# A change to a kernel

A Trainium2 kernel in raw Bass. Each change is traced through the code before it is run; then its result is given, and at the end why.

## The inputs

From the reference program:

~~~python
D_MODEL = 1024
BATCH = 1
SEQ = 256
DEPTH = 2
HEAD_DIM = 64
ATTN_SCALE = HEAD_DIM ** -0.5
SWA_HEADS = D_MODEL // 128
SWA_KV_HEADS = SWA_HEADS // 4
SWA_GROUP = SWA_HEADS // SWA_KV_HEADS
SWA_WINDOW = 128
SWA_BLOCK = 128
SC_WIDTH = D_MODEL // 2
SC_KSIZE = 3
MOBA_HEADS = D_MODEL // 128
MOBA_BLOCK = 256
MOBA_TOPK = 3
MOBA_QCHUNK = 32
N_ALIBI_HEADS = SWA_HEADS + MOBA_HEADS
FFN_HIDDEN = -(-8 * D_MODEL // (3 * 256)) * 256
ALPHA = (2 * DEPTH) ** 0.25
BETA = (8 * DEPTH) ** -0.25
LN_EPS = 1e-5
A_Q = SWA_HEADS * HEAD_DIM
A_KV = SWA_KV_HEADS * HEAD_DIM
C_QKV = MOBA_HEADS * HEAD_DIM
PROJ_SIZES = (A_Q, A_KV, A_KV,
              SC_WIDTH, SC_WIDTH, SC_WIDTH,
              C_QKV, C_QKV, C_QKV,
              D_MODEL, D_MODEL, D_MODEL)
PROJ_SPLITS = tuple(int(s) for s in np.cumsum(PROJ_SIZES)[:-1])
PROJ_WIDTH = int(sum(PROJ_SIZES))
CTX_LEN = 256
GRID_W = 64
EPS = 1e-6
HALF = 0.5
D_FF = 2816
N_ADA = 9
CONV_CH = 384
CONV_K = 31
N_HEADS = 8
def setup_inputs(seed=0):
    out = dict(first_inputs(seed))
    for name, value in second_inputs(seed + 1).items():
        if name != "x":
            out[name + "_2"] = value
    return out
def setup_inputs(seed=0):
    import zlib
    import numpy as np
    out = dict(_drawn_inputs(seed))
    spreads = {}
    factors = {'attn_sinks': 8.0,
     'ctx_2': 4.66,
     'g_ffn1_2': 8.0,
     'g_mix_2': 8.0,
     'b_dw_2': 32.433,
     'ln_g_conv_2': 46.503,
     'ln_b_conv_2': 51.507,
     'b_pw_conv_2': 32.049,
     'g_qnorm_2': 8.0,
     'w_uq_2': 2.749,
     'g_kvnorm_2': 8.0,
     'b_fourier_2': 31.445,
     'b_bgate_2': 24.105,
     'g_ffn2_2': 8.0,
     'g_final_2': 7.764}
    for name, (base, spread) in spreads.items():
        noise = np.random.default_rng([zlib.crc32(name.encode()), seed]).standard_normal(out[name].shape)
        drawn = base * np.exp(spread * noise) if base else spread * noise
        out[name] = jnp.asarray(drawn.astype(out[name].dtype))
    for name, factor in factors.items():
        out[name] = (out[name] * factor).astype(out[name].dtype)
    return out
~~~

## The kernel

This version passes the check below. Parts that the changes do not touch are left out, as marked.

~~~python
from contextlib import ExitStack
import numpy as np
import concourse.bass as bass
from concourse import mybir
ALU = mybir.AluOpType
ACT = mybir.ActivationFunctionType
F32 = mybir.dt.float32
F32R = mybir.dt.float32r
AX_X = mybir.AxisListType.X
P = 128
L = 2
D = 1024
DT = D // P
S = 256
QT = S // P
HD = 64
H = 8
FF = 2816
FT = FF // P
# ... lines 20 to 44 left out
SLOPES = [2.0 ** (-8.0 * (i + 1.0) / (2 * H)) for i in range(2 * H)]
ADA_TILES = L * NADA * DT
BESIDE = {"up00": 1, "up01": 2, "up02": 2, "up10": 1, "up11": 1, "up12": 1, "fup100": 1, "fdown100": 1, "fup101": 4,
          "fdown101": 3, "fup102": 4, "fup200": 3, "fdown200": 4, "fup201": 4, "fup202": 4, "fup110": 4, "fdown110": 4,
          "fup111": 4, "fup112": 3}
ALTERNATE = 2
# ... lines 51 to 56 stand in the diff
       [(j, LATENT) for j in range(9, 16)]]
LATENTS_IN = [EARLY + 5, 10]
class Follow:
    def __init__(self, sum_, root, inverse, spread, tiles):
        self.sum, self.root, self.inverse, self.spread, self.tiles = sum_, root, inverse, spread, tiles
DOWN = Follow(1, 2, 1, 2, {2: [0], 3: [1, 2], 4: [3], 5: [4, 5], 6: [6], 7: [7]})
# ... lines 63 to 66 left out
def stages():
# ... lines 68 to 72 left out
    for l in range(L):
        out.append((f"qkv{l}", [8] * 18))
        out.append((f"bbb{l}", [8] * 12))
        out.append((f"gate{l}", [8] * 24))
        out.append((f"merge{l}", [4] * 24))
# ... lines 78 to 89 left out
def passes():
    order = []
    for name, units in stages():
# ... lines 93 to 95 left out
        elif name in ("fdown102", "bout0", "fdown202"):
            order += [(name + "c", every), (name, every)]
        elif name == "fdown112":
            order += [(name, every), (name + "c", every)]
        elif name[:2] == "kv":
            keys_, values = [every[j] for j in KEYS], every[4:]
        elif name in ("q0", "q1"):
            l, n = name[1], FIRST_QUERIES[int(name[1])]
            order += [("kvk" + l, keys_), ("qa" + l, every[:n]), ("kvv" + l, values), ("qb" + l, every[n:])]
        elif name[:3] == "mix":
            order.append((name, [every[j] for j, _ in MIX[int(name[3])]]))
        elif name == "fup100":
            order.append((name + "c", every))
            up = every
        elif name == "fdown100":
# ... lines 111 to 114 left out
class Plan:
    def __init__(self):
        self.start, self.count, self.kt, self.offset = {}, {}, [], []
        size, place, at = {}, {}, 0
# ... lines 119 to 122 left out
        for name, units in passes():
            self.start[name], self.count[name] = len(self.kt), len(units)
            for unit in units:
                self.kt.append(size[unit])
                self.offset.append(place[unit])
        self.units = len(self.kt)
        self.ada, at, loads = {}, 0, [0] * 4
# ... lines 130 to 138 left out
    def ada_iterations(self, tiles):
        return sum(e < tiles for e in self.ada_end) + 1
# ... lines 141 to 149 left out
    def wait(self, k=0):
        self.n += k
        self.eng.wait_ge(self.sem, self.n + self.per * self.it)
    def enter(self, it, per):
        self.it, self.per, self.at = it, per, self.n
# ... lines 155 to 168 left out
        self.first = FIRST_QUERIES[l]
# ... lines 170 to 191 left out
    out, at = {}, 0
# ... lines 193 to 206 left out
def program(nc, xT, ctxT, w_stream, w_ada, c_d, par1_d, par2_d, cst0_d, cst1_d, cst2_d, dft_d, out):
    plan = Plan()
    U = plan.start
    T2 = 2 * S
    with ExitStack() as ctx:
# ... lines 212 to 251 left out
        qa = sb(one, "qa", [P, 4, S])
        ka = sb(one, "ka", [P, S])
        va = sb(one, "va", [P, QT, P])
        sb(one, "unused", [P, 2 * S])
        lg = sb(one, "lg", [P, 2 * H, S])
# ... lines 257 to 261 left out
        vc = sb(one, "vc", [P, QT, 4 * P])
# ... lines 263 to 265 left out
        gates = [gates_a[:, :, 0:S], gates_b[:, :, 0:S], gates_c[:, :, :]]
        qc, kc = queries[:, 4:8, 0:S], keys[:, 4:8, 0:S]
        def y1(t, n=1):
            at = (slice(None), slice(t, t + n) if n > 1 else t, slice(S, T2)) if t < DT else \
                (slice(None), t - DT, slice(0, S))
            return yhi[at], ylo[at]
        logits = lg[:, :, :].rearrange("p a b -> p (a b)")
# ... lines 273 to 292 left out
        banks = [ctx.enter_context(nc.psum_tensor(f"bank{b}", [P, 512], F32)) for b in range(SLOTS)]
# ... lines 294 to 309 left out
        def in_group(i, first, n=GROUP):
# ... lines 311 to 329 left out
        s_split = sem("act_split_ready")
# ... lines 331 to 335 left out
        s_ahi = sem("act_high_ready")
# ... lines 337 to 376 left out
        def after(u):
            return s_free[u % SLOTS], plan.freed(u) + 1
# ... lines 379 to 432 left out
        def _(pool):
# ... lines 434 to 461 left out
            def merge_pairs(l):
                for m in range(DT):
                    at = MERGE_ROWS * (m % 2)
                    pool.wait_ge(*after(U[f"merge{l}"] + 3 * m))
                    pool.wait_ge(*after(U[f"merge{l}"] + 3 * m + 1))
                    nc.gpsimd.tensor_tensor(lg[:, at, :], lg[:, at, :], lg[:, at + 1, :], ALU.add).then_inc(s_paired, 1)
            pool.wait_ge(s_used, SLOTS)
            pool.dma_start(cs[:, :, :], c_d.rearrange("p (s d) -> p s d", s=2)).then_inc(s_c, 16)
            for name, (first, per, _, _) in plan.ada.items():
# ... lines 471 to 475 left out
                if name in free:
                    stage, j = free[name]
                    pool.wait_ge(*after(U[stage] + j))
# ... lines 479 to 505 left out
                elif plan.count[name] > SLOTS:
# ... lines 507 to 520 left out
        def _(act):
            val, stat, turned, head, applied = (Tally(act, s) for s in (s_val, s_stat, s_turned, s_head, s_applied))
            sc = nc.scalar
            def high(u, it=0, per=0):
# ... lines 525 to 530 left out
                sc.copy(whi[:, u % SLOTS, 0:n], raw[:, u % SLOTS, 0:n]).then_inc(s_high, 1)
            def stream(u0, n, per, evac, tallies=(), then=None, ahead=False):
                iters = n // per
                if then is not None:
                    for j in range(n):
                        if ahead:
                            high(u0 + j + AHEAD)
                        evac(j % per, j // per)
                        if not ahead:
                            high(u0 + j + AHEAD)
                        then(j)
                    return
                def body(i):
                    for j in range(per):
                        if ahead:
                            high(u0 + j + AHEAD, i, per)
                        evac(j, i)
                        if not ahead:
                            high(u0 + j + AHEAD, i, per)
                repeat(act, iters - 1, body, tallies)
                for j in range(per):
                    if ahead:
                        high(u0 + n - per + j + AHEAD)
                    evac(j, iters - 1)
                    if not ahead:
                        high(u0 + n - per + j + AHEAD)
            def done(u0, j, i, per):
                act.wait_ge(s_used, u0 + j + per * i + 1)
            def bank(u0, j):
                return banks[(u0 + j) % SLOTS]
# ... lines 561 to 565 left out
            for m in range(DT):
                if m % 2 == 0:
                    act.wait_ge(s_x[m // 2], 16)
                sc.copy(x1hi[:, m, :], x1[:, m, :]).then_inc(s_ahi, 1)
# ... lines 570 to 584 left out
            def turned1(k):
                turned.wait(1)
                sc.copy(pt1[:, k % 2, 0:TRI], banks[6 + k % 2][:, 0:TRI]).then_inc(s_pt, 1)
            def high1(g, half):
                head.wait(1)
                j = 2 * (g % 2) + half
                sc.copy(y1((0, 8)[g // 2] + j)[0], banks[2 + half][:, 0:S]).then_inc(s_ahi, 1)
            def attend1(i):
# ... lines 593 to 597 left out
                if i == CONV_HIGH_AT:
                    val.wait(1)
                    sc.copy(y1hi[:, 4:8, :], bbb[:, 8:12, :]).then_inc(s_ahi, 1)
                for g, k in in_group(i, 5):
                    exp1(g, k)
            def hidden(name, c0, c1, sg, hid, ht, then=None, tile=0):
                u0 = U[name]
                sc.preload_act_table(ACT.Silu)
                def evac(j, i):
                    k = j // 2
                    if j % 2 == 0:
                        done(u0, j, i, 4)
                        sc.activation(sg(k)[:, c0:c1], bank(u0, j)[:, c0:c1], ACT.Silu).then_inc(read(u0, j), 1)
                    else:
                        act.wait_ge(*after_at(u0, j, i, 4))
                        sc.copy(ht[:, 2 * i + (tile + k), c0:c1], hid(k)[:, c0:c1]).then_inc(s_ahi, 1)
                stream(u0, plan.count[name], 4, evac, then=then, ahead=True)
            def squares1(m):
                val.wait(1)
                sc.activation(lg[:, m:m + 2, :], x1[:, m:m + 2, :], ACT.Square).then_inc(s_nsq, 1)
# ... lines 618 to 620 left out
            def beside_norm1(u0):
                def then(j):
                    if j == 4:
                        for m in (0, 2):
                            val.wait(1)
                            sc.activation(lg[:, m:m + 2, :], x1[:, m:m + 2, :], ACT.Square).then_inc(s_hsq, 1)
                        val.wait(1)
                    if j > 4:
                        act.wait_ge(*after(u0 + j))
                    if j >= 4:
                        sc.activation(lg[:, j, :], x1[:, j, :], ACT.Square).then_inc(s_hsq if j < 7 else s_lastsq, 1)
                return then
            def norm1(name, g, b):
                sc.preload_act_table(ACT.Sqrt)
                stream(U[name], 8, 4, lambda j, i: None, then=beside_norm1(U[name]))
# ... lines 636 to 641 left out
                for m in range(DT):
# ... lines 643 to 645 left out
                    sc.activation(x1hi[:, m, :], lg[:, m, :], ACT.Identity, bias=bm, scale=gm).then_inc(s_nhi, 1)
                    if m % 2:
                        for n in (m - 1, m):
                            sc.activation(x1[:, n, :], lg[:, n, :], ACT.Identity, bias=b[:, n:n + 1],
                                          scale=g[:, n:n + 1]).then_inc(s_ahi, 1)
            def half_square(s, m, u0=None):
                if u0 is not None:
                    act.wait_ge(*after(u0 + m))
# ... lines 654 to 665 left out
            def late_shifts(l, which, s, tiles):
                waiting = []
                def then(j):
                    while waiting:
                        half_shift(l, which, s, waiting.pop(0))
                    waiting.extend(tiles.get(j, ()))
# ... lines 672 to 674 left out
            def to_second(j):
# ... lines 676 to 684 left out
                if j in (7, 8):
                    for m in range(4 * (j - 7), 4 * (j - 6)):
                        if m % 2 == 0:
                            val.wait(1)
                        sc.activation(h[:, m, S:T2], lg[:, m, :], ACT.Identity, bias=b[:, m:m + 1],
# ... lines 690 to 692 left out
                    for m in range(4 * (j - 9), 4 * (j - 8)):
                        half_square(1, m)
                if j == 13:
                    half_root(1, 2)
                    sc.preload_act_table(ACT.Silu)
            def beside_shift(c):
# ... lines 699 to 705 stand in the diff
                    done(u0, j, 0, 0)
# ... lines 707 to 715 stand in the diff
                u1 = U[f"bbb{l}"]
                if l == 0:
                    act.wait_ge(s_const, 6 * 16)
                    act.wait_ge(s_c, 16)
                    sc.activation(cs[:, :, :], cs[:, :, :], ACT.Silu).then_inc(s_aval, 1)
                sc.preload_act_table(ACT.Exp)
                for i in range(BESIDE_UNITS):
                    high(u1 + i + AHEAD)
                    done(u1, i, 0, 0)
                    to = bbb[:, i, :] if i < 12 else gates[(i - 12) // DT][:, (i - 12) % DT, :]
                    sc.copy(to, pair(u1, i)[:, 0:S]).then_inc(read(u1, i), 1)
                    attend1(i)
                attend1(BESIDE_UNITS)
                sc.preload_act_table(ACT.Sigmoid)
# ... lines 730 to 737 stand in the diff
                def evac_m(j):
                    if j % 3 == 0 and j:
                        merged(j // 3 - 1)
                    if j in (4, 7, 10):
                        gate_rows(1, (j - 4) // 3)
                    if j == 23:
                        merged(DT - 1)
                um = U[f"merge{l}"]
                for j in range(24):
                    if j < 23:
# ... lines 748 to 753 stand in the diff
                    if l == L - 1 and c == 1:
                        sc.preload_act_table(ACT.Sqrt)
                        half_root(0, 0)
                    hidden(f"up{l}{c}", 0, S, lambda k: lg[:, k, :], lambda k: lg[:, 2 + k, :], y1hi,
                           beside_shift(2) if l == L - 1 and c == 2 else None)
                    if l == L - 1 and c == 0:
# ... lines 760 to 762 left out
                        stream(U[f"down{l}{c}"], 8, 4, lambda j, i: None, then=beside_squares)
                    elif l == L - 1 and c == 1:
                        stream(U[f"down{l}{c}"], 8, 4, lambda j, i: None, then=beside_shift(1))
                    elif l < L - 1 and c == len(CHUNKS) - 1:
                        norm1(f"down{l}{c}", p1("ln2_g", l, DT), p1("ln2_b", l, DT))
                    else:
                        stream(U[f"down{l}{c}"], 8, 4, lambda j, i: None)
            def square(m, c0, u0):
                act.wait_ge(*after(u0 + m))
                sc.activation(big1[:, m, c0:T2], h[:, m, c0:T2], ACT.Square).then_inc(s_nsq, 1)
            def update(u0, c0):
# ... lines 774 to 776 left out
                stream(u0, 8, 4, evac)
# ... lines 778 to 794 left out
            def follow(l, which, s, f, before, silu=False):
# ... lines 796 to 805 left out
                shifts = late_shifts(l, which, s, f.tiles)
                return then
            def seam(one_, other, s, l, which):
                sc.preload_act_table(ACT.Sqrt)
                stream(U[one_], 8, 4, lambda j, i: None, then=lambda j: half_square(s, j - 1, U[one_]) if j else None)
# ... lines 811 to 815 left out
                stream(U[other], 8, 4, lambda j, i: None, then=then)
            def ffn2(l, f, which, before):
                up, down = f"fup{f}{l}", f"fdown{f}{l}"
                if l == 0 and f == "1":
                    hidden2("fup100c", 0, S, to_second)
                    stream(U["fdown100c"], 8, 4, lambda j, i: None,
                           then=late_shifts(0, 0, 1, AT_CHANGE))
                    hidden2("fup100", S, T2)
                elif before:
# ... lines 825 to 829 left out
                stream(U[down + "0"], 8, 4, lambda j, i: None)
                hidden2(up + "1", 0 if before is not None else S, T2)
                stream(U[down + "1"], 8, 4, lambda j, i: None)
                hidden2(up + "2", 0 if before is not None else S, T2)
            def query(l, j, from_):
                c0, u = S if l == L - 1 else 0, query_unit(l, j)
                done(u, 0, 0, 0)
                sc.copy(big1[0:QK, j, c0:T2], from_[0:QK, c0:T2])
                sc.copy(swapped[l][j // 2][:, j % 2 * S:(j % 2 + 1) * S], from_[QK:P, S:T2]).then_inc(read(u, 0), 1)
            def values(l, first):
                u0 = U[f"kvv{l}"]
                for j in range(first, first + 2):
# ... lines 842 to 846 left out
                    sc.copy(vt[:, t:t + 2, first * P:(first + 2) * P],
                            bank(u0, j)[:, :].rearrange("p (t c) -> p t c", t=2)).then_inc(read(u0, j), 1)
            def attention2(l):
# ... lines 850 to 858 left out
                def turned2(n):
                    nk = (heads.at(n)[1] + 1) * S
                    turned.wait(1)
                    sc.copy(pp[:, 2 + n % 2, 0:nk], banks[6 + n % 2][:, 0:nk]).then_inc(s_pt, 1)
# ... lines 863 to 874 left out
                for n in range(N + 1):
# ... lines 876 to 884 left out
                    if heads.closes(n):
                        head.wait(1)
                        j = n // (2 * heads.per) - 1
                        sc.copy(yhi[:, j, c0:T2], banks[2][:, c0:T2]).then_inc(s_ahi, 1)
# ... lines 889 to 910 left out
            for l in range(L):
# ... lines 912 to 921 left out
                for at, (j, (ca, cb)) in enumerate(MIX[l]):
                    high(u0 + at + AHEAD)
                    done(u0, at, 0, 0)
                    src = bank(u0, at)[:, ca:cb]
                    if j == 2:
                        ins = sc.copy(vt[HD:QK, 3, ca:cb], src[HD:QK, :])
                        if cb == T2:
                            ins = sc.copy(big1[HD:QK, 2, 0:S], bank(u0, at)[QK:P, S:T2])
                        ins.then_inc(read(u0, at), 1)
                    elif 9 <= j < 12:
                        sc.activation(acc[:, j - 9, ca:cb], src, ACT.Sigmoid).then_inc(read(u0, at), 1)
                    else:
                        to = (big1[:, j, ca:cb] if j < 2 else vt[:, j - 3, ca:cb] if j < 6 else
                              big2[:, 4 + j - 6, ca:cb] if j < 9 else big2[:, j - 12, ca:cb])
                        sc.copy(to, src).then_inc(read(u0, at), 1)
                    then(at)
                    at -= LATENTS_IN[l]
                    if at == 0:
                        act.wait_ge(*after(u0 + LATENTS_IN[l]))
# ... lines 941 to 951 left out
                    if at == 4:
                        val.wait(1)
                        for m in range(KVT):
                            val.wait(1)
                            sc.copy(yhi[:, m, :], big1[:, m, :]).then_inc(s_ahi, 1)
                    if at == 5:
                        for m in range(QLT):
                            val.wait(1)
                            sc.copy(yhi[:, (2, 3, 8)[m], c0:T2], vt[:, m, c0:T2]).then_inc(s_ahi, 1)
                N = FG * (2 - c0 // S)
                u0 = U[f"kvk{l}"]
                def channels(n):
                    stat.wait(1)
                    sc.copy(big1[:, 2 + n % 2, :], banks[4 + n % 2][:, :]).then_inc(s_aop, 1)
                def transformed(n):
                    g, s = n % FG, n // FG + c0 // S
                    head.wait(1)
                    sc.copy(yhi[:, 4 + g, s * S:(s + 1) * S], banks[6 + n % 2][:, 0:S]).then_inc(s_ahi, 1)
                def key(at):
# ... lines 971 to 973 left out
                    sc.copy(big2[0:HD, 2 * j, :], bank(u0, at)[0:HD, :])
                    sc.copy(big2[0:HD, 2 * j + 1, :], bank(u0, at)[HD:P, :]).then_inc(read(u0, at), 1)
# ... lines 976 to 991 left out
                def evac_g2(j, i):
                    if j % 2 == 0:
                        br, m = (1, 0)[j % 4 // 2], 2 * i + j // 4
                        done(u3, j, i, 8)
                        sc.activation(pp[:, j // 2, c0:T2], bank(u3, j)[:, c0:T2], ACT.Sigmoid,
                                      bias=bg[:, bass.ds(br * DT + m, 1)]).then_inc(read(u3, j), 1)
                def sent_high(m):
                    val.wait(1)
                    sc.copy(mixed(m, 0)[:, c0:T2], big1[:, m, c0:T2]).then_inc(s_ahi, 1)
# ... lines 1001 to 1017 left out
        def _(dve):
# ... lines 1019 to 1028 left out
            def stream(u0, n, per, evac, tallies=(), then=None, ahead=False, late=lambda j, i: None):
                iters = n // per
                if then is not None:
                    for j in range(n):
                        evac(j % per, j // per)
                        low(u0 + j + AHEAD)
                        late(j % per, j // per)
                        then(j)
                    return
                def body(i):
                    for j in range(per):
                        if ahead:
                            low(u0 + j + AHEAD, i, per)
                        evac(j, i)
                        if not ahead:
                            low(u0 + j + AHEAD, i, per)
                        late(j, i)
                repeat(dve, iters - 1, body, tallies)
                for j in range(per):
                    if ahead:
                        low(u0 + n - per + j + AHEAD)
                    evac(j, iters - 1)
                    if not ahead:
                        low(u0 + n - per + j + AHEAD)
                    late(j, iters - 1)
            def done(u0, j, i, per):
                dve.wait_ge(s_used, u0 + j + per * i + 1)
            def bank(u0, j):
                return banks[(u0 + j) % SLOTS]
            def read(u0, j):
                return s_free[(u0 + j) % SLOTS]
            def rest(dst, src, hi):
                ve.tensor_tensor(dst, src, hi.bitcast(F32), ALU.subtract).then_inc(s_split, 1)
# ... lines 1062 to 1161 left out
            def short_conv(l, part):
                if part == 0:
                    dve.wait_ge(*after(U[f"bbb{l}"] + 11))
# ... lines 1165 to 1183 left out
            def hidden(name, c0, c1, sg, hid, hi, lo, then=None, tile=0):
# ... lines 1185 to 1202 left out
                stream(u0, plan.count[name], 4, evac, [(ahi, 2)], then, late=late)
            def diagonal(dst, value, n):
                ve.tensor_tensor(dst.rearrange("p (t c) -> p t c", t=n), ident.unsqueeze(1).to_broadcast([P, n, P]),
# ... lines 1206 to 1211 left out
            def variance1(m):
# ... lines 1213 to 1216 left out
                chained(ve.tensor_tensor(lg[:, 0:2, :], lg[:, 0:2, :], lg[:, m:m + 2, :], ALU.add))
                if m == DT - 2:
                    ve.tensor_tensor(lg[:, 0, :], lg[:, 0, :], lg[:, 1, :], ALU.add).then_inc(s_dop, 1)
# ... lines 1220 to 1223 left out
            def scaled1():
                mean.wait(1)
                for m in range(0, DT, 2):
                    ve.tensor_tensor(lg[:, m:m + 2, :], x1[:, m:m + 2, :],
# ... lines 1228 to 1231 left out
            def norm1(name, first):
                u0 = U[name]
                half = -1.0 / (D // 2)
                def evac(r, i):
# ... lines 1236 to 1239 left out
                    if first:
                        ins = ve.scalar_tensor_tensor(x1[:, j, :], x1[:, j, :], ALPHA, bank(u0, j)[:, 0:S],
                                                      ALU.mult, ALU.add)
                    else:
                        ins = ve.tensor_tensor(x1[:, j, :], x1[:, j, :], bank(u0, j)[:, 0:S], ALU.add)
                    ins.then_inc(read(u0, j), 1)
                    if j in (1, 2, 3, 5, 6):
                        dve.wait_ge(*after(u0 + j))
# ... lines 1248 to 1254 left out
                def then(j):
                    if j == 4:
                        mean.wait(1)
                        dve.wait_ge(*after(u0 + 4))
# ... lines 1259 to 1277 left out
                for m in range(0, DT, 2):
# ... lines 1279 to 1281 left out
                    ve.tensor_tensor(lg[:, m:m + 2, :], x1[:, m:m + 2, :],
# ... lines 1283 to 1342 left out
            def half_tiles(l, which, s, at, rms):
                made = []
                def then(j):
                    tiles = at.get(j, ())
                    if 0 in tiles:
                        mean.wait(1)
                    for m in tiles:
# ... lines 1350 to 1352 left out
                    made.extend(tiles)
                    if DT - 1 in tiles:
# ... lines 1355 to 1357 left out
            def follow(l, which, s, f):
                tiles = half_tiles(l, which, s, f.tiles, banks[4 + QT * s])
                def then(j):
                    if j == f.inverse:
                        half_inverse(s)
                    tiles(j)
                return then
            def residual1(u0, first, last=True, then=None):
                def evac(j, i):
                    done(u0, j, i, 4)
                    m = 4 * i + j
                    if first:
                        ins = ve.scalar_tensor_tensor(x1[:, m, :], x1[:, m, :], ALPHA, bank(u0, j)[:, 0:S],
                                                      ALU.mult, ALU.add)
                    else:
                        ins = ve.tensor_tensor(x1[:, m, :], x1[:, m, :], bank(u0, j)[:, 0:S], ALU.add)
                    ins.then_inc(read(u0, j), 1)
                    if last and m:
                        dve.wait_ge(*after(u0 + m))
# ... lines 1377 to 1383 left out
                stream(u0, 8, 4, evac, then=then)
# ... lines 1385 to 1397 left out
            for l in range(L):
                for u in range(U[f"qkv{l}"], U[f"qkv{l}"] + 18):
# ... lines 1400 to 1407 left out
                u0 = U[f"merge{l}"]
                def merged_rest(m):
                    ahi.wait(1)
                    rest(x1lo[:, m, :], lg[:, MERGE_ROWS * (m % 2) + 3, :], x1hi[:, m, :])
                def evac_m(j):
                    br, m = j % 3, j // 3
                    at = MERGE_ROWS * (m % 2)
# ... lines 1415 to 1421 stand in the diff
                    if br == 2:
                        dve.wait_ge(*after(u0 + j))
                        dve.wait_ge(s_paired, DT * l + m + 1)
                        ve.tensor_tensor(lg[:, at + 3, :], lg[:, at, :], lg[:, at + 2, :], ALU.add).then_inc(s_val, 1)
                        if m == DT - 2:
                            low(u0 + 21 + AHEAD)
# ... lines 1428 to 1436 left out
                for c, n in enumerate(CHUNKS):
                    if l == L - 1 and c == 1:
                        half_inverse(0)
                    hidden(f"up{l}{c}", 0, S, lambda k: lg[:, k, :], lambda k: lg[:, 2 + k, :], y1hi, y1lo,
# ... lines 1441 to 1487 left out
            def update(name, c0, end, gate, c1=None, then=None):
                u0 = U[name]
                def evac(j, i):
                    done(u0, j, i, 4)
                    m = 4 * i + j
                    for s in range(c0 // S, end // S):
                        cols = slice(s * S, (s + 1) * S)
                        ins = ve.scalar_tensor_tensor(h[:, m, cols], bank(u0, j)[:, cols], gate(m, s), h[:, m, cols],
# ... lines 1496 to 1503 left out
                stream(u0, 8, 4, evac, then=then)
# ... lines 1505 to 1523 left out
            def ffn2(l, f, which, split):
# ... lines 1525 to 1531 left out
                elif split:
# ... lines 1533 to 1541 left out
                hidden2(up + "1", 0 if split else S, T2)
                update(down + "1", 0 if split else S, T2, gate_of(f))
                hidden2(up + "2", 0 if split else S, T2)
# ... lines 1545 to 1565 left out
            def rope(l, j):
                if j % 2:
                    bcast = lambda t: t.unsqueeze(1).to_broadcast([ROPE, 2, S])
                    dve.wait_ge(*after(query_unit(l, j)))
# ... lines 1570 to 1574 left out
            def attention2(l, conv):
# ... lines 1576 to 1591 left out
                def branch4(k):
                    if k % 2:
                        m = k // 2
                        dve.wait_ge(*after(u4 + k - 1))
# ... lines 1596 to 1644 left out
            for l in range(L):
# ... lines 1646 to 1661 left out
                for at, (j, (ca, cb)) in enumerate(MIX[l]):
                    low(u0 + at + AHEAD)
                    if 9 <= j < 12 and cb == T2:
                        m = j - 9
                        dve.wait_ge(*after(u0 + at))
# ... lines 1667 to 1673 left out
                    if at == 1:
                        dve.wait_ge(*after(u0 + [EARLY + 2, 10][l]))
# ... lines 1676 to 1721 left out
                def evac_m2(j, i):
                    if j % 2 == 0:
                        return
                    br, m = (1, 0)[j % 4 // 2], 2 * i + j // 4
# ... lines 1726 to 1756 left out
        def _(pe):
            te = nc.tensor
            split, sq, dop, aop, prob, pt, hlow, hsum, lastsq, nhi = (
                Tally(pe, s) for s in (s_split, s_sq, s_dop, s_aop, s_prob, s_pt, s_hlow, s_hsum, s_lastsq, s_nhi))
            def two_units(u, hi, lo, c0, c1, late=8, from_=split):
# ... lines 1762 to 1784 left out
            def two_units_normed(u, hi, lo, c0, c1):
# ... lines 1786 to 1790 left out
                for k in range(n + 2):
# ... lines 1792 to 1798 left out
                    if k >= 2:
                        split.wait(1)
# ... lines 1801 to 1812 left out
            def to_second(j):
                if j == 0:
                    spread(banks[6][:, 0:S], xsum)
                if j == 5:
                    by_token(lg[:, 0, :], 0, QT)
# ... lines 1818 to 1826 left out
            def unit(u0, j, i, per, hi, lo, c0, c1, paired=False, fresh=False):
                u = u0 + j
                pe.wait_ge(s_low, u + 1 + per * i)
                if paired:
                    pe.wait_ge(*after(u - 2))
                elif plan.freed(u):
                    pe.wait_ge(s_free[u % SLOTS], plan.freed(u) + per // SLOTS * i)
                for a in range(c0, c1, S):
                    cols = slice(a, a + S)
                    out_ = banks[u % (2 if paired else SLOTS)][:, cols]
                    for k in range(plan.kt[u]):
                        if fresh and a == c0:
                            split.wait(1)
                        w = slice(k * P, (k + 1) * P)
                        te.matmul(out_, whi[:, u % SLOTS, w], hi(k)[:, cols], start=k == 0, stop=False)
                        te.matmul(out_, whi[:, u % SLOTS, w], lo(k)[:, cols], start=False, stop=False)
                        ins = te.matmul(out_, wlo[:, u % SLOTS, w], hi(k)[:, cols], start=False,
                                        stop=k == plan.kt[u] - 1)
                ins.then_inc(s_used, 1)
# ... lines 1846 to 1862 left out
            def stream(u0, n, per, hi, lo, c0, c1, ready=False, late=8, from_=split, normed=False):
                iters = n // per
                first = 0
                if ready:
                    if normed:
                        two_units_normed(u0, lambda k: hi(0, k), lambda k: lo(0, k), c0, c1)
                    else:
                        two_units(u0, lambda k: hi(0, k), lambda k: lo(0, k), c0, c1, late, from_)
                    for j in range(2, per):
                        unit(u0, j, 0, 0, lambda k: hi(j, k), lambda k: lo(j, k), c0, c1)
                    first = 1
                def body(i):
                    for j in range(per):
                        unit(u0 + first * per, j, i, per, lambda k: hi(j, k), lambda k: lo(j, k), c0, c1)
                repeat(pe, iters - first, body, [])
            tile = lambda t: (lambda j, k: t[:, k, :])
            x1h, x1l = tile(x1hi), tile(x1lo)
            def scores1(l, g, k):
# ... lines 1881 to 1885 left out
                q, keys = (qa, ka[:, :]) if kind == "a" else (qc, kc[:, hh // 2, :])
# ... lines 1887 to 1896 left out
            def outputs1(g, k):
# ... lines 1898 to 1900 left out
                if g and k % 2 == 0:
                    split.wait(2 if (g, k) == (3, 2) else 1)
                c, v = (hh // 4, va) if kind == "a" else (hh, vc)
# ... lines 1904 to 1917 left out
            def each(name, hi, lo, c0, c1, then, from_=None, late=8):
# ... lines 1919 to 1924 left out
                for j in range(first, plan.count[name]):
                    unit(u0, j, 0, 0, lambda k: hi(j, k), lambda k: lo(j, k), c0, c1)
                    then(j)
            def norm1(name, hi, lo):
                each(name, hi, lo, 0, S, lambda j: spread(banks[6][:, 0:S], xsum) if j == 4 else None, split, 1)
                dop.wait(1)
                pe.wait_ge(*after(U[name] + 7))
# ... lines 1932 to 1938 left out
                for t in range(QT):
                    rows, out_ = slice(t * P, (t + 1) * P), banks[4 + t][:, 0:1]
                    te.matmul(out_, lg[:, 0, rows], ones[:, 0:1], start=True, stop=False)
                    ins = te.matmul(out_, lg[:, 7, rows], ones[:, 0:1], start=False, stop=True)
# ... lines 1943 to 1946 left out
            for l in range(L):
                u0 = U[f"qkv{l}"]
                hi_, lo_ = (lambda k: x1hi[:, k, :]), (lambda k: x1lo[:, k, :])
                if l == 0:
                    two_units(u0, hi_, lo_, 0, S, late=4)
                else:
                    two_units_normed(u0, hi_, lo_, 0, S)
# ... lines 1954 to 1960 stand in the diff
                        unit(u0, j, 0, 0, hi_, lo_, 0, S)
# ... lines 1962 to 1977 stand in the diff
                    if l == L - 1 and c == 1:
                        spread(banks[4][:, 0:S], rs2[:, 0:S])
                    if l < L - 1 and c == len(CHUNKS) - 1:
                        norm1(f"down{l}{c}", tile(y1hi), tile(y1lo))
                        continue
                    stream(U[f"down{l}{c}"], 8, 4, tile(y1hi), tile(y1lo), 0, S, ready=True, late=1)
# ... lines 1984 to 1998 left out
            def seam(one_, other, s, hi, lo, late):
                each(one_, hi, lo, s * S, (s + 1) * S, lambda j: None, split, late)
                each(other, hi, lo, (1 - s) * S, (2 - s) * S, follow(s, DOWN))
            y2h, y2l = tile(yhi), tile(ylo)
            def ffn2(l, f, split_):
                up, down, c0 = f"fup{f}{l}", f"fdown{f}{l}", 0 if split_ else S
                n = 2 * CHUNKS2[0]
                if l == 0 and f == "1":
                    hlow.wait(DT)
                    each("fup100c", u2h, u2l, 0, S, to_second)
                    for j in range(8):
                        unit(U["fdown100c"], j, 0, 0, lambda k: yhi[:, k, :], lambda k: ylo[:, k, :], 0, S,
                             fresh=j == 0)
                    stream(U["fup100"], n, 4, u2h, u2l, S, T2, ready=True, from_=hlow)
                    stream(U["fdown100"], 8, 4, y2h, y2l, S, T2, ready=True, late=1)
                elif split_:
                    each(up + "0c", u2h, u2l, 0, S, follow(1, UP), hlow)
                    stream(U[up + "0l"], EARLY, 4, u2h, u2l, S, T2, ready=True, from_=hlow)
                    split.wait(EARLY // 2)
                    stream(U[up + "0"], n - EARLY, 4, u2h, u2l, 0, T2)
                    stream(U[down + "0"], 8, 4, y2h, y2l, 0, T2, ready=True, late=1)
                else:
                    stream(U[up + "0"], n, 4, u2h, u2l, S, T2, ready=True)
                    stream(U[down + "0"], 8, 4, y2h, y2l, S, T2, ready=True, late=1)
                stream(U[up + "1"], 2 * CHUNKS2[1], 4, u2h, u2l, c0, T2)
                stream(U[down + "1"], 8, 4, y2h, y2l, c0, T2, ready=True, late=1)
                stream(U[up + "2"], 2 * CHUNKS2[2], 4, u2h, u2l, c0, T2)
            def query(l, j, paired):
                qt_ = [2, 3, 8]
                unit(query_unit(l, j), 0, 0, 0, lambda k: yhi[:, qt_[k], :], lambda k: ylo[:, qt_[k], :],
# ... lines 2029 to 2031 left out
            def attention2(l):
# ... lines 2033 to 2048 left out
                def outputs(n):
# ... lines 2050 to 2052 left out
                    if heads.closes(n):
                        split.wait(1)
# ... lines 2055 to 2060 left out
                def unit4(k):
                    gate = k % 2 == 0
                    unit(u4, k, 0, 0, lambda t: uhi[:, t, :] if gate else yhi[:, FG + t, :],
                         lambda t: ulo[:, t, :] if gate else ylo[:, FG + t, :], c0, T2, True)
                pe.wait_ge(s_kcopy, 16 * (l + 1))
                pe.wait_ge(*after(U[f"qa{l}"] + FIRST_QUERIES[l] - 1))
# ... lines 2067 to 2069 left out
                for n in range(N + 1):
                    if n < N:
                        turn_(n)
                    if n == 1:
                        pe.wait_ge(*after(U[f"kvv{l}"] + 3))
# ... lines 2075 to 2093 left out
                split.wait(1)
# ... lines 2095 to 2097 left out
            for l in range(L):
# ... lines 2099 to 2109 left out
                while at < len(MIX[l]):
# ... lines 2111 to 2114 left out
                    else:
                        unit(u0, at, 0, 0, lambda k: uhi[:, k, :], lambda k: ulo[:, k, :], ca, cb)
# ... lines 2117 to 2124 left out
                pe.wait_ge(*after(u0 + units - 1))
# ... lines 2126 to 2134 left out
                def transformed(n):
                    aop.wait(1)
                    if n > 1:
                        split.wait(QLT + 1 if n == 2 else 1)
# ... lines 2139 to 2146 left out
                def key(at):
                    if at == 0:
                        split.wait(KVT)
                    unit(u0, at, 0, 0, lambda k: yhi[:, k, :], lambda k: ylo[:, k, :], 0, T2)
# ... lines 2151 to 2160 left out
                split.wait(2)
                values(l, 0)
                attention2(l)
                pe.wait_ge(*after(U[f"bm{l}"] - 2))
                def rows(part):
                    def at(j, k):
                        if j == 1 and part == 0 and k == 0:
                            pe.wait_ge(*after(U[f"bm{l}"] - 1))
# ... lines 2169 to 2174 left out
                stream(U[f"bm{l}"], 4 * DT, 8, rows(0), rows(1), c0, T2)
                sent_h, sent_l = (lambda j, k: mixed(k, 0)), (lambda j, k: mixed(k, 1))
                if last:
                    stream(U["bout1"], 8, 4, sent_h, sent_l, S, T2, ready=True, late=1)
                    norm2(S)
                    ffn2(l, "2", False)
                    stream(U["fdown212"], 8, 4, y2h, y2l, S, T2, ready=True, late=1)
# ... lines 2182 to 2186 left out
def tiles(w, cols=P):
    k, n = w.shape
    return np.ascontiguousarray(w.reshape(k // P, P, n // cols, cols).transpose(2, 1, 0, 3)).reshape(n // cols, -1)
def by_feature(v):
    return np.moveaxis(v.reshape(v.shape[:-1] + (v.shape[-1] // P, P)), -1, 0).reshape(P, -1)
SWAP = np.arange(ROPE) ^ (ROPE // 4)
def weight_stream(a):
    out = []
# ... lines 2195 to 2201 stand in the diff
        out += swiglu_units(a["w_ffn_gate"][l], a["w_ffn_up"][l], a["w_ffn_down"][l], CHUNKS)
    for l in range(L):
        for f in "12":
            if f == "2":
                w = a["w_in_2"][l]
                kr = w[:, 1408:1440]
                out += [tiles(w[:, 1152:1408]), tiles(np.concatenate([kr, kr, kr, kr[:, SWAP]], 1)),
                        tiles(w[:, 768:1152]), tiles(w[:, 0:768]), tiles(w[:, 1440:1952])]
                kv = a["w_ukv_2"][l].reshape(-1, H, 2, HD)
                out += [tiles(kv[:, :, 0].reshape(-1, H * HD)), tiles(kv[:, :, 1].reshape(-1, H * HD))]
                q = a["w_uq_2"][l].reshape(-1, H, QK)
                out.append(tiles(np.concatenate([q, q[:, :, HD + SWAP]], 2).reshape(-1, H * P)))
                g = tiles(a["w_bgate_2"][l])
                br = [tiles(a[x][l]) for x in ("w_pw_conv_2", "w_o_mla_2", "w_fourier_2")]
                out += [y for m in range(DT) for y in (g[2 * DT + m], br[2][m])]
                out += [y for m in range(DT) for b in (1, 0) for y in (g[b * DT + m], br[b][m])]
                out.append(tiles(a["w_out_2"][l]))
# ... lines 2219 to 2221 left out
def swiglu_units(gate, up, down, chunks):
    own = np.stack([tiles(gate), tiles(up)], 1).reshape(2 * FT, -1)
    out, t = [], 0
    for n in chunks:
        out += [own[2 * t:2 * (t + n)], tiles(down[t * P:(t + n) * P])]
# ... lines 2227 to 2281 left out
~~~

## The check

Each version is built for the chip and then run in the instruction-level simulator with its race detector on. The run must end, and the outputs must be finite and agree with the reference within bounds. A version can fail by a data race, a semaphore race, a deadlock, NaN or inf, wrong values, a read of memory that it has not written, or a refusal by the build. The simulator fills memory that was never written with NaN and refuses most reads of bytes that still belong to an earlier tile.

## Change 1, to the kernel above

~~~diff
--- before.py
+++ after.py
@@ -51,6 +51,7 @@
 MERGE_ROWS = 4
 KEYS = (2, 3, 0, 1)
 FIRST_QUERIES = (2, 4)
+VALUES_AT = 6
 CTX, LATENT, BOTH = (0, S), (S, 2 * S), (0, 2 * S)
 MIX = [[(j, CTX) for j in range(EARLY)] + [(j, LATENT) for j in range(EARLY)] + [(j, BOTH) for j in range(EARLY, 16)],
        [(j, LATENT) for j in (0, 1, 3, 4, 5, 6, 7, 8)] + [(0, CTX), (1, CTX), (2, BOTH)] +
@@ -699,7 +700,7 @@
                 return lambda j: half_shift(0, 0, 0, APPLY_AT[c].index(j) + 4 * (c - 1)) if j in APPLY_AT[c] else None
             for l in range(L):
                 u0 = U[f"qkv{l}"]
-                dst = [qa[:, j, :] for j in range(4)] + [ka[:, :], None] + [qc[:, j, :] for j in range(4)] + \
+                dst = [qa[:, j, :] for j in range(4)] + [ka[:, :]] + [None] * 5 + [qc[:, j, :] for j in range(4)] + \
                     [kc[:, j, :] for j in range(4)]
                 for j in range(18):
                     high(u0 + j + AHEAD)
@@ -707,9 +708,9 @@
                     if j == 5:
                         sc.copy(va[:, :, :], bank(u0, j)[:, 0:S].rearrange("p (t c) -> p t c", t=QT)
                                 ).then_inc(read(u0, j), 1)
-                    elif j >= 14:
+                    elif VALUES_AT <= j < VALUES_AT + 4:
                         t, first = j % 2, j - j % 2
-                        sc.copy(vc[:, t, (first - 14) * P:(first - 12) * P],
+                        sc.copy(vc[:, t, (first - VALUES_AT) * P:(first - VALUES_AT + 2) * P],
                                 bank(u0, first)[:, t * S:(t + 1) * S]).then_inc(read(u0, first + 1 - t), 1)
                     else:
                         sc.copy(dst[j], bank(u0, j)[:, 0:S]).then_inc(read(u0, j), 1)
@@ -730,8 +731,6 @@
                 def gate_rows(i, br):
                     rows = gates[br][:, 4 * i:4 * i + 4, :]
                     sc.activation(rows, rows, ACT.Sigmoid).then_inc(s_gate, 1)
-                for br in range(3):
-                    gate_rows(0, br)
                 def merged(m):
                     val.wait(1)
                     sc.copy(x1hi[:, m, :], lg[:, MERGE_ROWS * (m % 2) + 3, :]).then_inc(s_ahi, 1)
@@ -748,6 +747,8 @@
                         high(um + j + AHEAD + (j > 20))
                     if j == 20:
                         high(um + 21 + AHEAD)
+                    if j < 3:
+                        gate_rows(0, j)
                     evac_m(j)
                 norm1(f"out{l}", p1("ln1_g", l, DT), p1("ln1_b", l, DT))
                 for c, n in enumerate(CHUNKS):
@@ -1415,7 +1416,8 @@
                     if j % 12 < 3:
                         dve.wait_ge(s_gate, 6 * l + 3 * (j // 12) + j % 12 + 1)
                     done(u0, j, 0, 0)
-                    ve.tensor_tensor(lg[:, at + br, :], gates[br][:, m, :], bank(u0, j)[:, 0:S],
+                    own = banks[j] if j < 2 else bank(u0, j)
+                    ve.tensor_tensor(lg[:, at + br, :], gates[br][:, m, :], own[:, 0:S],
                                      ALU.mult).then_inc(read(u0, j), 1)
                     if br == 0 and m:
                         merged_rest(m - 1)
@@ -1954,7 +1956,7 @@
                 for j in range(2, 18):
                     if j == 5:
                         units_v(u0 + j, 1, hi_, lo_, QT)
-                    elif j >= 14:
+                    elif VALUES_AT <= j < VALUES_AT + 4:
                         if j % 2 == 0:
                             units_v(u0 + j, 2, hi_, lo_, QT)
                     else:
@@ -1962,16 +1964,22 @@
                 for i in range(BESIDE_UNITS):
                     unit(U[f"bbb{l}"], i, 0, 0, hi_, lo_, 0, S, True)
                     if i == 0:
-                        pe.wait_ge(*after(U[f"qkv{l}"] + 13))
+                        for j in range(VALUES_AT):
+                            pe.wait_ge(*after(U[f"qkv{l}"] + j))
                         pe.wait_ge(s_const, 6 * 16)
                     if i == 8:
-                        pe.wait_ge(*after(U[f"qkv{l}"] + 17))
+                        for j in range(14, 18):
+                            pe.wait_ge(*after(U[f"qkv{l}"] + j))
                     attend1(l, i)
-                split.wait(2)
                 for i in (-2, -1):
                     pe.wait_ge(*after(U[f"merge{l}"] + i))
-                stream(U[f"merge{l}"], 24, 12, lambda j, k: y1(4 * (j % 3) + k)[0],
-                       lambda j, k: y1(4 * (j % 3) + k)[1], 0, S)
+                for j in range(24):
+                    if j == 2:
+                        split.wait(2)
+                    if j in (2, 3):
+                        pe.wait_ge(*after(U[f"merge{l}"] + j - 2))
+                    unit(U[f"merge{l}"], j, 0, 0, lambda k: y1(4 * (j % 3) + k)[0],
+                         lambda k: y1(4 * (j % 3) + k)[1], 0, S, j < 2)
                 norm1(f"out{l}", x1h, x1l)
                 for c, n in enumerate(CHUNKS):
                     stream(U[f"up{l}{c}"], 2 * n, 4, x1h, x1l, 0, S, ready=c == 0, normed=c == 0)
@@ -2195,7 +2203,8 @@
     for l in range(L):
         w = a["w_in"][l]
         q = w[:, 0:512].reshape(D, 2, 4, HD).transpose(0, 2, 1, 3).reshape(D, 512)
-        out += [tiles(q), tiles(w[:, 512:768]), tiles(w[:, 2304:3840]), tiles(w[:, 768:2304]), tiles(w[:, 3840:])]
+        out += [tiles(q), tiles(w[:, 512:768]), tiles(w[:, 3328:3840]), tiles(w[:, 2304:3328]), tiles(w[:, 768:2304]),
+                tiles(w[:, 3840:])]
         br = [tiles(a[f"w_branch_{x}"][l]) for x in "abc"]
         out += [b[m] for m in range(DT) for b in br]
         out.append(tiles(a["w_out"][l]))
~~~

### Trace

1. Hunks in order.
 - `VALUES_AT = 6`: a new constant.
 - ACT `dst`: one entry for `ka`, five `None`, then `qc` and `kc`.
 - ACT value evacuation moves from units 14..17 to 6..9 and writes `vc`.
 - ACT `gate_rows(0, br)` moves from before the merge into its trips j = 0, 1, 2 (`s_gate`).
 - DVE merge reads `banks[j]` for j < 2.
 - PE issues `units_v` at 6 and 8 instead of 14 and 16.
 - PE waits at i = 0 become units 0..5, and at i = 8 units 14..17.
 - PE merge is unrolled. The first two units are `paired`, and `split.wait(2)` moves to j = 2.
 - `weight_stream` puts columns 3328:3840 ahead of 2304:3328.

2. Slot count. `SLOTS` is on a left-out line. Passing code uses `m = 4 * i + j` with `bank(u0, j)`, and `per // SLOTS * i` with per 4 and 12, so bank u % SLOTS must repeat every 4 units. SLOTS = 4 fits, with banks 4..7 declared elsewhere and used by attention. By the printed stages (merge after 18 + 12 + 24 units), merge0 starts at unit 54. With 154 units per layer if the stages run straight on (54 + 24 + 8 + 44 + 24), qkv1 is 154 and merge1 is 208.

3. Weights against destinations. Units 0..3 are q, 4 is `ka`, 5 is `va`. Columns 3328:3840 are the last 512 of the C block, the values, giving units 6..9. Columns 2304:3328 are C queries then keys, units 10..13 and 14..17. `dst` has 4 + 1 + 5 = 10 entries before `qc`, so `dst[10]` is `qc[0]` and `dst[14]` is `kc[0]`. The unit total stays 18. Order and destinations agree.

4. Value evacuation by hand. At j = 6, t = 0 and first = 6: columns 0:2P of `vc`, bank of unit 6 columns 0:S, increment to unit 7's slot. At j = 7, t = 1: the same bank columns S:2S, increment to unit 6's slot. Trips 8 and 9 give columns 2P:4P. The bank's own slot is released by its second reader. In layer 0, unit 10 reuses bank 2 and needs two frees of slot 2, from units 2 and 7. Unit 11 needs two of slot 3, from 3 and 6. Units 16 and 17 reuse banks 0 and 1, whose latest frees come from 9 and 8. Each slot still gets one increment per unit, so `plan.freed` holds. The body of `units_v` is left out. The passing calls use it at even offsets with two units, and at unit 5 of each layer. The printed part shows no dependence on offset 14.

5. Can units 6 and 7 starve each other of weights? `units_v(u0+6, 2)` needs both weights. ACT runs `high(u0 + j + AHEAD)` ahead of waiting for unit j, so for any AHEAD of at least 1 unit 7's high half is issued before ACT waits on unit 6. Old units 14 and 15 had the same parity. No cycle arises.

6. Does attention start before its data or banks are ready? At i = 0 the paired bbb unit waits `after(u - 2)`, which is qkv unit 16. ACT evacuated 0..16 in order on its FIFO, whose strictness the Trainium skill's PSUM page states. So `qa`, `ka`, `va`, `vc`, `qc` and three `kc` tiles are written before `attend1(l, 0)`; the listed waits on 0..5 add nothing later. At i = 1 the paired unit waits for unit 17, so the fourth `kc` tile follows. The waits at i = 8 are thresholds already passed.

7. Banks at that seam. Layer 0: units 16 and 17 sit in banks 0 and 1, exactly the banks of bbb units 0 and 1, which wait for them. Layer 1: units 14..17 sit in banks 0..3. bbb unit 0 writes bank 0 after unit 16 was read, and bbb unit 1 writes bank 1 after 17. Only unit 17 in bank 3 may still be unread during i = 0. Banks 2 and 3 are read by `high1` as head outputs, and `exp1` is lagged by `in_group(i, 5)`, so outputs come after later units. The score bank lines are left out; `banks[6 + k % 2]` takes the transposes. No printed access to bank 3 occurs at i = 0.

8. First merge units. `unit(..., 0, S, j < 2)` makes j = 0 and 1 write banks u % 2. Starts 54 and 208 are even, so these are banks 0 and 1, matching DVE's `banks[j]`. Their last occupants are the final two gate units, released through the waits on offsets −2 and −1, repeated by `paired`.

9. Who guards banks 0 and 1 next? Layer 0: unit 54 writes bank 0 but frees slot 2. Unit 56 writes bank 0, and its ordinary wait covers slot 0 only. The new line `pe.wait_ge(*after(U[f"merge{l}"] + j - 2))` at j = 2 waits for slot 2 after unit 54, and at j = 3 for unit 55. Unit 58 in bank 2 waits on slot 2, counted with unit 54, and follows `split.wait(2)`, so the last head's reads are done. Layer 1: units 208 and 209 use their normal banks; 210 takes bank 2 after the split wait. Both seams are ordered.

10. Are the y1 operands ready before the moved `split.wait(2)`? j = 0 reads tiles 0..3, j = 1 tiles 4..7, j = 2 tiles 8..11. By `high1`, groups 0 and 1 make tiles 0..3, groups 2 and 3 make 8..11. The earlier waits in `outputs1` sum to 2 + 2 + 1 + 2 = 7: tiles 0, 1, 2, 3, 8, 9 and the single conv residue for 4..7. The extra count at (3, 2) is the conv one. The final 2 belongs to tiles 10 and 11, needed only from j = 2. The low half follows the high copy, so both are ready. The placement of the conv `rest` itself is left out.

11. Gate order and deadlock. ACT now runs high, `gate_rows(0, 0)`, high, `gate_rows(0, 1)`, high, `gate_rows(0, 2)`; `gate_rows(1, ...)` follow at j = 4, 7, 10. The `s_gate` sequence is unchanged: DVE needs 1, 2, 3, then 4 to 6 from j = 12. With AHEAD of at most 3, the high at j = 1 needs at most unit 0 used and at j = 2 unit 1. Neither waits on a gate. PE unit 2 waits for DVE's unit 0, which needs `gate_rows(0, 0)`, already ahead of those highs. `merged(0)` comes at j = 3, after the third gate. No cycle.

12. Unrolled merge counters. With i = 0 and per = 0, `unit` waits `s_low` at u + 1 and, from j = 2, `plan.freed(u)`; the old loop added 12 // 4 = 3 per trip for the same values. The lambdas over j are used within their trip. Operand shapes remain [P, 256].

13. Weighing. No fault was found. The riskiest new access is unit 56 writing bank 0, which DVE reads for unit 54 under another slot's semaphore; the explicit `after(merge + j - 2)` closes it. Residual doubt lies in the left-out `units_v`, the score banks at i = 0 in layer 1, and the conv residue's position. The forecast is a pass.

Verdict before the run: it passes the check (chance of passing: 86 in 100).

### Result

The version passed the check. It also gave the right result on a Trainium2 chip.

## Why change 1 passed

A near version failed with a data race:

~~~text
PsumBankConflict: PSUM bank conflict (core 0): PE WRITE(bank2) and the earlier DVE READ(bank2) both use PSUM bank 2, partitions 0-31, and nothing orders them: the earlier instruction is DVE instruction #174 and engine PE is only synchronized with DVE instructions through #172.
Prior Instruction I-8683 : DVE TensorTensor wait:S[act_high_ready]>=16 out=[dt.float32r@ylo_set+1024:[[4608, 128], [1, 256]]] in=[dt.float32@bank2_set:[[512, 128], [1, 256]], dt.float32@yhi_set+1024:[[4608, 128], [1, 256]]] op=AluOpType.subtract  update:S[act_split_ready]++1
[cut]
~~~

From that version to this one:

~~~diff
--- before.py
+++ after.py
@@ -1417,5 +1417,6 @@
                         dve.wait_ge(s_gate, 6 * l + 3 * (j // 12) + j % 12 + 1)
                     done(u0, j, 0, 0)
-                    ve.tensor_tensor(lg[:, at + br, :], gates[br][:, m, :], bank(u0, j)[:, 0:S],
+                    own = banks[j] if j < 2 else bank(u0, j)
+                    ve.tensor_tensor(lg[:, at + br, :], gates[br][:, m, :], own[:, 0:S],
                                      ALU.mult).then_inc(read(u0, j), 1)
                     if br == 0 and m:
@@ -1976,6 +1977,8 @@
                     if j == 2:
                         split.wait(2)
+                    if j in (2, 3):
+                        pe.wait_ge(*after(U[f"merge{l}"] + j - 2))
                     unit(U[f"merge{l}"], j, 0, 0, lambda k: y1(4 * (j % 3) + k)[0],
-                         lambda k: y1(4 * (j % 3) + k)[1], 0, S)
+                         lambda k: y1(4 * (j % 3) + k)[1], 0, S, j < 2)
                 norm1(f"out{l}", x1h, x1l)
                 for c, n in enumerate(CHUNKS):
~~~

The delicate place is the moved `split.wait(2)`. In the earlier code it stood before every merge unit. Now merge units 0 and 1 run ahead of it, while DVE may still read the last attention heads from banks 2 and 3.

In layer 0 the merge starts at unit 54, so its first two units would normally use exactly those banks. The final `j < 2` argument makes `unit` write `u % 2`, banks 0 and 1, after waits on the last two gate units. DVE follows with `own = banks[j] if j < 2 else bank(u0, j)`.

The near version lacks both. Its message names a PE write of bank 2 against DVE subtract #174, with PE synchronized only through #172. The output offset 1024 in `ylo` is tile 10, the first half of the last head group. The PE writer is not named; merge unit 0 of layer 0 is the likely one.

The redirect leaves units 54 and 55 signalling slots 2 and 3 while occupying banks 0 and 1. `pe.wait_ge(*after(U[f"merge{l}"] + j - 2))` therefore orders units 56 and 57 behind those reads; leaving out only that wait is not run. The bank rule comes from the message and agrees with the Trainium skill's PSUM page, which guards by bank and quadrant.

The trace in hindsight. The forecast was right. Steps 8 and 9 decided it, covering banks 0 and 1 and the wait before units 56 and 57. They did not state that units 54 and 55 would otherwise meet the unfinished reads of banks 2 and 3, the race that the near version shows.

Step 4 is false in "whose latest frees come from 9 and 8": units 12 and 13 use banks 0 and 1 in between, so the latest frees before 16 and 17 come from 12 and 13; trips 9 and 8 serve 12 and 13.

The message's `act_high_ready` value 16 equals 8 + 4 + 1 + 2 + 1, which supports step 10's count with the conv copy before tile 10. SLOTS, AHEAD and `units_v` rested on left-out lines.

To carry over. When a wait is moved past the first trips of a loop, list the banks those trips write and who may still read them. If a trip is redirected to another bank, check that the next writer of that bank waits on the semaphore the redirected trip really signals.
